# Two-layer transformer trunk: grouped-query attention with shared KV, plus MLPs

A Trainium2 kernel in Tile, and a series of changes to it. Each change is traced through the code, then its result is given.

The kernel runs 256 tokens in two halves of 128 through two layers of attention, output projection and MLP, with RMS norms around each. Weight tiles arrive by DMA in `raw` and are split by ScalarE and VectorE into `hi` and `lo`, so that TensorE forms float32-like products from three F32R partial products that accumulate in PSUM banks of tags `a` and `b`. Attention work is put on `agenda` and issued by `rounds` between weight tiles, so that scores, softmax, `turn` and `mix` overlap the projections. `col_pass` serves the output and down projections: it defers the last `ahead` tiles of half 1, so that `between` can normalise half 0 while TensorE still has work. Tile dependencies follow the order of the code, so a read waits for the writes that the code places ahead of it, and a new tile of a tag waits for a free slot.

## The inputs

The reference program's inputs, by name, type and shape:

~~~text
x: float32 [1, 256, 2048]
w_qkv_a: float32 [1, 2048, 2560]
sinks_a: float32 [1, 32]
w_o_a: float32 [1, 2048, 2048]
kv_norm: float32 [2048]
w_kv_shared: float32 [2048, 512]
w_q_b: float32 [1, 2048, 2048]
w_o_b: float32 [1, 2048, 2048]
norm_attn_pre: float32 [2, 2048]
norm_attn_post: float32 [2, 2048]
norm_mlp_pre: float32 [2, 2048]
norm_mlp_post: float32 [2, 2048]
w_up: float32 [2, 2048, 8192]
w_down: float32 [2, 8192, 2048]
~~~

## The kernel

This version passes the check below.

~~~python
from contextlib import ExitStack
import numpy as np
import concourse.bass as bass
import concourse.tile as tile
from concourse import mybir
from concourse.masks import make_identity
from concourse._compat import with_exitstack
F32 = mybir.dt.float32
F32R = mybir.dt.float32r
BF16 = mybir.dt.bfloat16
AF = mybir.ActivationFunctionType
ALU = mybir.AluOpType
AX = mybir.AxisListType
P = 128
T = 256
NH = 2
D = 2048
KT = D // P
H = 32
HKV = 4
G = H // HKV
HD = 64
KVD = HKV * HD
FF = 8192
FB = 2048
EPS = 1e-6
STAG = 5
RBUFS = 3
WBUFS = 6
SCORES = (3, 6)
TURNS = ((11, 12), (16, 18))
MIX = 3
WARM = 16
X1_AT = 2
SLOPES = [float(s) for s in np.exp2(-8.0 * np.arange(1, H + 1, dtype=np.float32) / H).astype(np.float32)]
MASKED = -1e32
@with_exitstack
def trunk(ctx: ExitStack, tc: tile.TileContext, x, w_qkv_a, sinks_a, w_o_a, kv_norm, w_kv_shared,
          w_q_b, w_o_b, n_attn_pre, n_attn_post, n_mlp_pre, n_mlp_post, w_up, w_down, out):
    nc = tc.nc
    pool = ctx.enter_context(tc.tile_pool(name="pool", bufs=1))
    psum = ctx.enter_context(tc.tile_pool(name="psum", bufs=4, space=bass.MemoryType.PSUM))
    def bank(tag, name):
        return psum.tile([P, 512], F32, tag=tag, name=name)
    nc.scalar.preload_act_table_set("natural_log_exp_and_others")
    xs = [pool.tile([P, D], F32, tag="res", bufs=2, name=f"x{hf}") for hf in range(NH)]
    def load_x(hf):
        for c in range(4):
            cs = slice(c * 512, (c + 1) * 512)
            nc.sync.dma_start(xs[hf][:, cs], x[0, hf * P:(hf + 1) * P, cs])
    load_x(0)
    ident = pool.tile([P, P], F32, name="ident")
    make_identity(nc, ident)
    warm = bank("a", "warm")
    for i in range(WARM):
        nc.tensor.transpose(warm[:, :P], ident, ident)
    eps = pool.tile([P, 1], F32, name="eps")
    nc.vector.memset(eps, EPS)
    gcol = pool.tile([P, 5 * KT], F32, name="gcol")
    def load_gains(i0, gains):
        n = len(gains) * KT
        raw = pool.tile([n, P], F32, name=f"graw{i0}")
        for i, g in enumerate(gains):
            nc.scalar.dma_start(raw[i * KT:(i + 1) * KT], g.rearrange("(k p) -> k p", p=P))
        ps = bank("b", "gps")
        nc.tensor.transpose(ps[:, :n], raw, ident[:n, :n])
        nc.vector.tensor_copy(gcol[:, i0 * KT:i0 * KT + n], ps[:, :n])
    load_gains(0, [n_attn_pre[0]])
    near = pool.tile([P, T], F32, name="near")
    full = pool.tile([P, T], F32, name="full")
    nc.gpsimd.iota(full, pattern=[[1, T]], base=-P, channel_multiplier=-1,
                   allow_small_or_imprecise_dtypes=True)
    nc.gpsimd.affine_select(out=full, in_=full, pattern=[[-1, T]], compare_op=ALU.is_ge, fill=MASKED,
                            base=P, channel_multiplier=1)
    nc.gpsimd.affine_select(out=near, in_=full, pattern=[[1, T]], compare_op=ALU.is_ge, fill=MASKED,
                            base=-1, channel_multiplier=-1)
    sink = pool.tile([P, H], F32, name="sink")
    nc.gpsimd.dma_start(sink, bass.AP(tensor=sinks_a.tensor, offset=sinks_a.offset, ap=[[0, P], [1, H]]))
    def weights(src, shape, gain=None):
        raw = pool.tile([P, *shape], F32, tag="raw", bufs=RBUFS, name="raw")
        hi = pool.tile([P, *shape], F32R, tag="hi", bufs=WBUFS, name="hi")
        lo = pool.tile([P, *shape], F32R, tag="lo", bufs=WBUFS, name="lo")
        nc.sync.dma_start(raw, src)
        if gain is None:
            nc.scalar.activation(hi, raw, AF.Copy)
            nc.vector.tensor_sub(lo, raw, hi.bitcast(F32))
        else:
            for i in range(shape[0]):
                c = gain[0] * KT + gain[1] + i
                g = gcol[:, c:c + 1]
                nc.scalar.activation(hi[:, i], raw[:, i], AF.Copy, scale=g)
                nc.vector.scalar_tensor_tensor(lo[:, i], raw[:, i], g, hi[:, i].bitcast(F32),
                                               op0=ALU.mult, op1=ALU.subtract)
        return hi, lo
    def rows(w, k0, nk, c0, nc_):
        return w[k0 * P:(k0 + nk) * P, c0:c0 + nc_].rearrange("(k p) n -> p k n", p=P)
    def rstd_of(parts):
        s = pool.tile([P, 6], F32, tag="stat", bufs=12, name="stat")
        nc.vector.reduce_sum(s[:, 0:1], parts, axis=AX.X)
        nc.scalar.activation(s[:, 1:2], s[:, 0:1], AF.Ln, bias=eps, scale=1.0 / D)
        nc.scalar.activation(s[:, 2:3], s[:, 1:2], AF.Exp, scale=-0.5)
        nc.vector.tensor_scalar(s[:, 3:4], s[:, 0:1], 1.0 / D, EPS, op0=ALU.mult, op1=ALU.add)
        nc.vector.scalar_tensor_tensor(s[:, 4:5], s[:, 2:3], s[:, 2:3], s[:, 3:4], op0=ALU.mult, op1=ALU.mult)
        nc.vector.tensor_scalar(s[:, 4:5], s[:, 4:5], -0.5, 1.5, op0=ALU.mult, op1=ALU.add)
        nc.vector.tensor_mul(s[:, 5:6], s[:, 2:3], s[:, 4:5])
        return s[:, 5:6]
    def square_sum(acc, src):
        junk = pool.tile([P, 512], BF16, tag="junk", bufs=2, name="junk")
        nc.scalar.activation(junk, src, AF.Square, accum_out=acc)
    def parts_tile():
        return pool.tile([P, 4], F32, tag="parts", bufs=8, name="parts")
    turned = [None]
    def x_rstd(hf):
        a = parts_tile()
        with tc.issue_after(turned[0]):
            for c in range(4):
                square_sum(a[:, c:c + 1], xs[hf][:, c * 512:(c + 1) * 512])
        return rstd_of(a)
    def add_normed(hf, ug, parts, each):
        r = rstd_of(parts)
        for c in range(4):
            cs = slice(c * 512, (c + 1) * 512)
            nc.vector.scalar_tensor_tensor(xs[hf][:, cs], ug[:, cs], r, xs[hf][:, cs], op0=ALU.mult, op1=ALU.add)
            each(hf, c)
    def to_T(dst, name):
        def each(hf, c):
            if not dst:
                dst.extend(act_tiles("x", name))
            pt = bank("b", f"pt{c}")
            for j in range(4):
                k = 4 * c + j
                nc.tensor.transpose(pt[:, j * P:(j + 1) * P], xs[hf][:, k * P:(k + 1) * P], ident)
            pt4 = pt.rearrange("p (j t) -> p j t", t=P)
            hi = dst[c][:, :, hf * P:(hf + 1) * P]
            turned[0] = nc.scalar.activation(hi, pt4, AF.Copy).ins
            nc.vector.tensor_sub(dst[c][:, :, T + hf * P:T + (hf + 1) * P], pt4, hi.bitcast(F32))
        return each
    def act_tiles(tag, name):
        return [pool.tile([P, 4, 2 * T], F32R, tag=tag, bufs=4, name=f"{name}{i}") for i in range(4)]
    def halves(tiles, k, hf):
        t = tiles[k // 4][:, k % 4]
        return t[:, hf * P:(hf + 1) * P], t[:, T + hf * P:T + (hf + 1) * P]
    def mm_tok(ps, xh, xl, wh, wl, first, last):
        nc.tensor.matmul(ps, xh, wh, start=first, stop=False)
        nc.tensor.matmul(ps, xh, wl, start=False, stop=False)
        nc.tensor.matmul(ps, xl, wh, start=False, stop=last)
    def head_proj(xT, w, c0, gi, second=None):
        acc = [bank("a", f"kv{hf}") for hf in range(NH)]
        def step(hf, i, hl):
            for j in range(2):
                k = 2 * i + j
                mm_tok(acc[hf], *halves(xT, k, hf), hl[0][:, j], hl[1][:, j], k == 0, k == KT - 1)
        n = KT // 2
        head = []
        for i in range(min(STAG, n)):
            head.append(weights(rows(w, 2 * i, 2, c0, 512), (2, 512), (gi, 2 * i)))
            step(0, i, head[i])
            if second and i == X1_AT:
                second()
        for i, hl in enumerate(head):
            step(1, i, hl)
        for i in range(STAG, n):
            hl = weights(rows(w, 2 * i, 2, c0, 512), (2, 512), (gi, 2 * i))
            for hf in range(NH):
                step(hf, i, hl)
        return acc
    def kv_evac(acc, r):
        ks = pool.tile([P, HKV, 2, T], F32R, tag="k", bufs=1, name="ks")
        vs = []
        pk = bank("b", "pk")
        for hf in range(NH):
            kt = pool.tile([P, KVD], F32, tag="kb", bufs=4, name="ktok")
            nc.scalar.activation(kt, acc[hf][:, :KVD], AF.Copy, scale=r[hf])
            v = pool.tile([P, HKV, 2, HD], F32R, tag="v", bufs=2, name="vs")
            src = acc[hf][:, KVD:].rearrange("p (g d) -> p g d", d=HD)
            nc.scalar.activation(v[:, :, 0, :], src, AF.Copy, scale=r[hf])
            nc.vector.scalar_tensor_tensor(v[:, :, 1, :], src, r[hf], v[:, :, 0, :].bitcast(F32),
                                           op0=ALU.mult, op1=ALU.subtract)
            vs.append(v)
            for j in range(2):
                nc.tensor.transpose(pk[:, j * T + hf * P:j * T + (hf + 1) * P], kt[:, j * P:(j + 1) * P], ident)
        for g in range(HKV):
            a = slice((g % 2) * HD, (g % 2) * HD + HD)
            b = slice(HD - (g % 2) * HD, P - (g % 2) * HD)
            src = pk[a, (g // 2) * T:(g // 2 + 1) * T]
            nc.scalar.activation(ks[a, g, 0], src, AF.Copy)
            nc.scalar.activation(ks[b, g, 0], src, AF.Copy)
            nc.vector.tensor_sub(ks[a, g, 1], src, ks[a, g, 0].bitcast(F32))
            nc.vector.tensor_sub(ks[b, g, 1], src, ks[a, g, 0].bitcast(F32))
        return ks, vs
    def q_proj(xT, w, g, gi):
        acc = [bank("a", f"q{i}") for i in range(2)]
        for i in range(KT // 2):
            hi, lo = weights(rows(w, 2 * i, 2, g * 512, 512), (2, 512), (gi, 2 * i))
            for j in range(2):
                k = 2 * i + j
                t = xT[k // 4][:, k % 4]
                for f in range(4):
                    o = acc[f // 2][:, (f % 2) * T:(f % 2 + 1) * T]
                    fs = slice(f * P, (f + 1) * P)
                    nc.tensor.matmul(o, hi[:, j, fs], t[:, :T], start=(k == 0 and f % 2 == 0), stop=False,
                                     skip_group_check=True)
                    nc.tensor.matmul(o, hi[:, j, fs], t[:, T:], start=False, stop=False, skip_group_check=True)
                    nc.tensor.matmul(o, lo[:, j, fs], t[:, :T], start=False, stop=(k == KT - 1),
                                     skip_group_check=True)
                rounds(1)
        qs = []
        for f in range(4):
            src = acc[f // 2][:, (f % 2) * T:(f % 2 + 1) * T]
            q = pool.tile([P, 2, T], F32R, tag="q", bufs=4, name=f"qs{f}")
            for e in range(2):
                a = slice(e * HD, e * HD + HD)
                b = slice(HD - e * HD, P - e * HD)
                nc.scalar.activation(q[a, e], src[a], AF.Copy, scale=0.125)
                nc.vector.scalar_tensor_tensor(q[b, e], src[a], 0.125, q[a, e].bitcast(F32),
                                               op0=ALU.mult, op1=ALU.subtract)
            qs.append(q)
        return qs
    agenda, clock = [], [0]
    def plan(after, fn):
        agenda.append((clock[0] + after, len(agenda), fn))
    def rounds(n):
        for _ in range(n):
            clock[0] += 1
            due = sorted(e for e in agenda if e[0] <= clock[0])
            for e in due:
                agenda.remove(e)
                e[2]()
    def attention(g, qs, ks, vs, oT, dist, with_sink, r, std):
        def scores(qb, hp):
            nk = P * (qb + 1)
            if hp == 0:
                pr[qb] = pool.tile([P, G, T], F32, tag="acc", bufs=2, name="pr")
                st[qb] = pool.tile([P, 5, G], F32, tag="st", bufs=4, name="st")
            ps = bank("b", "sc")
            biases = []
            for e in range(2):
                h = 2 * hp + e
                gh = g * G + h
                o = ps[:, e * T:(e + 1) * T]
                lhs = qs[hp][:, e, qb * P:(qb + 1) * P]
                bias = pool.tile([P, T], F32, tag="bias", bufs=4, name="bias")
                nc.gpsimd.tensor_scalar(bias[:, :nk], dist[:, T - nk:], std[qb], SLOPES[gh], op0=ALU.mult, op1=ALU.mult)
                nc.tensor.matmul(o, lhs, ks[:, g, 0], start=True, stop=False)
                nc.tensor.matmul(o, lhs, ks[:, g, 1], start=False, stop=True)
                biases.append(bias)
            for e, bias in enumerate(biases):
                h = 2 * hp + e
                gh = g * G + h
                o = ps[:, e * T:e * T + nk]
                nc.vector.tensor_tensor_reduce(pr[qb][:, h, :nk], o, bias[:, :nk], r[qb],
                                               sink[:, gh:gh + 1] if with_sink else MASKED,
                                               ALU.add, ALU.max, st[qb][:, 0, h:h + 1])
        def softmax(qb):
            nk = P * (qb + 1)
            mx, nmax, ssum, es, rs = (st[qb][:, i] for i in range(5))
            nc.vector.tensor_scalar(nmax, mx, -1.0, None, op0=ALU.mult)
            if with_sink:
                nc.vector.tensor_sub(es, sink[:, g * G:(g + 1) * G], mx)
                nc.scalar.activation(es, es, AF.Exp)
            for h in range(G):
                p = pr[qb][:, h, :nk]
                nc.scalar.activation(p, p, AF.Exp, bias=nmax[:, h:h + 1], accum_out=ssum[:, h:h + 1])
            if with_sink:
                nc.vector.tensor_add(ssum, ssum, es)
            nc.vector.reciprocal(rs, ssum)
            for h in range(G):
                p = pr[qb][:, h, :nk]
                if h % 4 == 0:
                    nc.scalar.activation(p, p, AF.Copy, scale=rs[:, h:h + 1])
                else:
                    nc.vector.tensor_scalar(p, p, rs[:, h:h + 1], None, op0=ALU.mult)
        def turn(qb, b, kb):
            pt = bank("b", "pT")
            for j in range(4):
                nc.tensor.transpose(pt[:, j * P:(j + 1) * P], pr[qb][:, 4 * b + j, kb * P:(kb + 1) * P], ident)
            ph = pool.tile([P, 512], F32R, tag="pT", bufs=4, name="ph")
            pl = pool.tile([P, 512], F32R, tag="pT", bufs=4, name="pl")
            nc.scalar.activation(ph, pt, AF.Copy)
            nc.vector.tensor_sub(pl, pt, ph.bitcast(F32))
            pT[qb, b, kb] = ph, pl
        def mix(qb, b):
            po = bank("b", "po")
            for kb in range(qb + 1):
                ph, pl = pT.pop((qb, b, kb))
                v = vs[kb][:, g].rearrange("p a d -> p (a d)")
                nc.tensor.matmul(po, v, ph, start=(kb == 0), stop=False)
                nc.tensor.matmul(po, v, pl, start=False, stop=(kb == qb))
            po4 = po.rearrange("p (a e t) -> p a e t", e=2, t=P)
            tmp = pool.tile([P, 2, P], F32, tag="kb", bufs=4, name="otmp")
            o = pool.tile([P, 2, P], F32, tag="kb", bufs=4, name="ofull")
            for e in range(2):
                a = slice(e * HD, e * HD + HD)
                c = slice(HD - e * HD, P - e * HD)
                nc.scalar.activation(tmp[a], po4[c, :, e], AF.Copy)
                nc.vector.tensor_add(o[a], po4[a, :, e], tmp[a])
            hi = oT[g][:, 2 * b:2 * b + 2, qb * P:(qb + 1) * P]
            lo = oT[g][:, 2 * b:2 * b + 2, T + qb * P:T + (qb + 1) * P]
            nc.scalar.activation(hi, o, AF.Copy)
            nc.gpsimd.tensor_sub(lo, o, hi.bitcast(F32))
        pr, st, pT = {}, {}, {}
        for qb in range(2):
            for hp in range(G // 2):
                plan(SCORES[qb] + hp, lambda qb=qb, hp=hp: scores(qb, hp))
            plan(SCORES[qb] + G // 2, lambda qb=qb: softmax(qb))
            for b in range(2):
                for kb in range(qb + 1):
                    plan(TURNS[qb][b] + kb, lambda qb=qb, b=b, kb=kb: turn(qb, b, kb))
                plan(TURNS[qb][b] + qb + MIX, lambda qb=qb, b=b: mix(qb, b))
    def col_pass(xT, w, r0, p, tag, ahead, evac, between=None):
        ps = [[bank(tag, f"o{hf}{c}") for c in range(2)] for hf in range(NH)]
        def step(hf, k, hl):
            for c in range(2):
                cs = slice(c * 512, (c + 1) * 512)
                mm_tok(ps[hf][c], *halves(xT, k, hf), hl[0][:, cs], hl[1][:, cs], k == 0, k == KT - 1)
        tail = []
        for k in range(KT):
            r = r0 + k * P
            hl = weights(w[r:r + P, p * 1024:(p + 1) * 1024], (1024,))
            step(0, k, hl)
            rounds(1)
            if k < KT - ahead:
                step(1, k, hl)
                rounds(1)
            else:
                tail.append((k, hl))
        for c in range(2):
            evac(0, 2 * p + c, ps[0][c])
        if between:
            between()
        for k, hl in tail:
            step(1, k, hl)
        for c in range(2):
            evac(1, 2 * p + c, ps[1][c])
    def o_proj(oT, w, gain, each):
        grow = gain_row(gain)
        ug = accumulators("ug")
        parts = [parts_tile() for _ in range(NH)]
        def evac(hf, c, ps):
            cs = slice(c * 512, (c + 1) * 512)
            square_sum(parts[hf][:, c:c + 1], ps)
            nc.vector.tensor_mul(ug[hf][:, cs], ps, grow[:, cs])
        col_pass(oT, w, 0, 0, "a", 1, evac)
        col_pass(oT, w, 0, 1, "a", STAG, evac, lambda: add_normed(0, ug[0], parts[0], each))
        add_normed(1, ug[1], parts[1], each)
    def mlp(xT, wu, wd, gi, gain, r_of, each):
        grow = gain_row(gain)
        acc = accumulators("mlp")
        parts = [parts_tile() for _ in range(NH)]
        r = rb = None
        nb = FF // FB
        for fb in range(nb):
            hT = act_tiles("o", f"h{fb}")
            for j in range(4):
                c0 = fb * FB + j * 512
                if fb == 0 and j == 0:
                    u = head_proj(xT, wu, c0, gi)
                    r = [r_of(hf) for hf in range(NH)]
                    rb = over_partitions(r)
                    up_tok(u, r, hT[j])
                else:
                    up_feat(xT, wu, c0, gi, rb, hT[j], "b" if j % 2 == 0 else "a")
            def evac(hf, c, ps, fb=fb):
                a = acc[hf][:, c * 512:(c + 1) * 512]
                if fb == 0:
                    nc.scalar.activation(a, ps, AF.Copy)
                else:
                    nc.vector.tensor_add(a, ps, a)
                if fb == nb - 1:
                    square_sum(parts[hf][:, c:c + 1], a)
                    nc.gpsimd.tensor_mul(a, a, grow[:, c * 512:(c + 1) * 512])
            last = fb == nb - 1
            col_pass(hT, wd, fb * FB, 0, "b", 1, evac)
            col_pass(hT, wd, fb * FB, 1, "a", STAG if last else 1, evac,
                     (lambda: add_normed(0, acc[0], parts[0], each)) if last else None)
        add_normed(1, acc[1], parts[1], each)
    def over_partitions(r):
        pr = bank("b", "rbp")
        for hf in range(NH):
            w = pool.tile([P, P], F32, tag="rw", bufs=2, name="rw")
            nc.vector.tensor_copy(w, r[hf].to_broadcast([P, P]))
            nc.tensor.transpose(pr[:, hf * P:(hf + 1) * P], w, ident)
        rb = pool.tile([P, T], F32, tag="rb", bufs=1, name="rb")
        nc.vector.tensor_copy(rb, pr[:, :T])
        return rb
    def up_tok(acc, r, hT):
        for hf in range(NH):
            h = pool.tile([P, 512], F32, tag="pT", bufs=4, name="htok")
            nc.scalar.activation(h, acc[hf], AF.Relu, scale=r[hf])
            nc.vector.tensor_mul(h, h, h)
            pt = bank("b", "hpt")
            for j in range(4):
                nc.tensor.transpose(pt[:, j * P:(j + 1) * P], h[:, j * P:(j + 1) * P], ident)
            pt4 = pt.rearrange("p (j t) -> p j t", t=P)
            hi = hT[:, :, hf * P:(hf + 1) * P]
            nc.scalar.activation(hi, pt4, AF.Copy)
            nc.vector.tensor_sub(hT[:, :, T + hf * P:T + (hf + 1) * P], pt4, hi.bitcast(F32))
    def up_feat(xT, w, c0, gi, rb, hT, tag):
        acc = [bank(tag, f"u{f}") for f in range(4)]
        for i in range(KT // 2):
            hi, lo = weights(rows(w, 2 * i, 2, c0, 512), (2, 512), (gi, 2 * i))
            for f in range(4):
                fs = slice(f * P, (f + 1) * P)
                for j in range(2):
                    k = 2 * i + j
                    t = xT[k // 4][:, k % 4]
                    nc.tensor.matmul(acc[f], hi[:, j, fs], t, start=(k == 0), stop=False, skip_group_check=True)
                    nc.tensor.matmul(acc[f][:, :T], lo[:, j, fs], t[:, :T], start=False, stop=(k == KT - 1),
                                     skip_group_check=True)
        for f in range(4):
            s = pool.tile([P, T], F32, tag="kb", bufs=4, name="us")
            h = pool.tile([P, T], F32, tag="kb", bufs=4, name="uh")
            nc.scalar.activation(s, acc[f][:, T:], AF.Copy)
            nc.vector.tensor_add(s, acc[f][:, :T], s)
            nc.gpsimd.tensor_mul(s, s, rb)
            nc.vector.scalar_tensor_tensor(h, s, 0.0, s, op0=ALU.max, op1=ALU.mult)
            nc.scalar.activation(hT[:, f, :T], h, AF.Copy)
            nc.vector.tensor_sub(hT[:, f, T:], h, hT[:, f, :T].bitcast(F32))
    def gain_row(g):
        t = pool.tile([P, D], F32, tag="k", bufs=1, name="grow")
        nc.scalar.dma_start(t, bass.AP(tensor=g.tensor, offset=g.offset, ap=[[0, P], [1, D]]))
        return t
    def accumulators(name):
        return [pool.tile([P, D], F32, tag="acc", bufs=2, name=f"{name}{hf}") for hf in range(NH)]
    def store(hf, c):
        cs = slice(c * 512, (c + 1) * 512)
        nc.sync.dma_start(out[0, hf * P:(hf + 1) * P, cs], xs[hf][:, cs])
    xT = []
    turn_x = to_T(xT, "xa0")
    for c in range(4):
        turn_x(0, c)
    def second_half():
        load_x(1)
        load_gains(1, [n_mlp_pre[0], kv_norm, n_attn_pre[1], n_mlp_pre[1]])
        for c in range(4):
            turn_x(1, c)
    layers = [(w_qkv_a[0], D, 0, w_qkv_a[0], 0, True, near, w_o_a[0]),
              (w_kv_shared, 0, 2, w_q_b[0], 3, False, full, w_o_b[0])]
    for layer, (w_kv, c_kv, g_kv, w_q, g_q, with_sink, dist, w_o) in enumerate(layers):
        kv = head_proj(xT, w_kv, c_kv, g_kv, second_half if layer == 0 else None)
        r = [x_rstd(hf) for hf in range(NH)]
        std = []
        for hf in range(NH):
            s = pool.tile([P, 1], F32, tag="std", bufs=2, name="std")
            nc.vector.reciprocal(s, r[hf])
            std.append(s)
        ks, vs = kv_evac(kv, r)
        oT = act_tiles("o", f"o{layer}")
        for g in range(HKV):
            attention(g, q_proj(xT, w_q, g, g_q), ks, vs, oT, dist, with_sink, r, std)
        xT = []
        o_proj(oT, w_o, n_attn_post[layer], to_T(xT, f"xm{layer}"))
        xm, xT = xT, []
        mlp(xm, w_up[layer], w_down[layer], 1 + 3 * layer, n_mlp_post[layer], x_rstd,
            to_T(xT, "xa1") if layer == 0 else store)
_INS = ["x", "w_qkv_a", "sinks_a", "w_o_a", "kv_norm", "w_kv_shared", "w_q_b", "w_o_b", "norm_attn_pre",
        "norm_attn_post", "norm_mlp_pre", "norm_mlp_post", "w_up", "w_down"]
_OUTS = [((1, T, D), "float32")]
def kernel(**inputs):
    import concourse.bacc as _bacc
    from concourse.bass_utils import run_bass_kernel_spmd as _run
    nc = _bacc.Bacc("TRN2", target_bir_lowering=False, num_devices=1)
    arrays, args = {}, []
    for name in _INS:
        a = np.ascontiguousarray(inputs[name])
        arrays[f"in_{name}_dram"] = a
        args.append(nc.dram_tensor(f"in_{name}_dram", a.shape, mybir.dt.from_np(a.dtype), kind="ExternalInput").ap())
    for i, (shape, dtype) in enumerate(_OUTS):
        dt = mybir.dt.from_np(np.dtype(dtype))
        args.append(nc.dram_tensor(f"out_{i}_dram", shape, dt, kind="ExternalOutput").ap())
    with tile.TileContext(nc) as tc:
        trunk(tc, *args)
    r = _run(nc, [arrays], core_ids=[0])
    return r.results[0]["out_0_dram"]
~~~

## The check

Each version is built for the chip and then run in the instruction-level simulator with its race detector on. The run must end, and the outputs must be finite and agree with the reference within bounds. A version can fail by a data race (a PSUM bank conflict among them), a semaphore race, a deadlock, NaN or inf, wrong values, a read of memory that it has not written, or a refusal by the build. The simulator fills memory that was never written with NaN and refuses most reads of bytes that still belong to an earlier tile. Tile gives a tile its slot at its first write; tiles of one tag take their slots in the order in which the code first writes them, while other ready work may be reordered; a deadlock over slots is found when the kernel is built.

## Change 1, to the kernel above

~~~diff
--- before.py
+++ after.py
@@ -309,29 +309,30 @@
                 plan(TURNS[qb][b] + qb + MIX, lambda qb=qb, b=b: mix(qb, b))
     def col_pass(xT, w, r0, p, tag, ahead, evac, between=None):
         ps = [[bank(tag, f"o{hf}{c}") for c in range(2)] for hf in range(NH)]
-        def step(hf, k, hl):
-            for c in range(2):
-                cs = slice(c * 512, (c + 1) * 512)
-                mm_tok(ps[hf][c], *halves(xT, k, hf), hl[0][:, cs], hl[1][:, cs], k == 0, k == KT - 1)
+        n = KT // 2
+        def step(hf, i, c, hl):
+            for j in range(2):
+                k = 2 * i + j
+                mm_tok(ps[hf][c], *halves(xT, k, hf), hl[0][:, j], hl[1][:, j], k == 0, k == KT - 1)
+            if i == n - 1:
+                evac(hf, 2 * p + c, ps[hf][c])
+        late = (ahead + 1) // 2
+        tiles = [(i, c) for i in range(n - late) for c in range(2)]
+        tiles += [(i, c) for c in range(2) for i in range(n - late, n)]
         tail = []
-        for k in range(KT):
-            r = r0 + k * P
-            hl = weights(w[r:r + P, p * 1024:(p + 1) * 1024], (1024,))
-            step(0, k, hl)
+        for t, (i, c) in enumerate(tiles):
+            hl = weights(rows(w, r0 // P + 2 * i, 2, p * 1024 + c * 512, 512), (2, 512))
+            step(0, i, c, hl)
             rounds(1)
-            if k < KT - ahead:
-                step(1, k, hl)
+            if t < len(tiles) - ahead:
+                step(1, i, c, hl)
                 rounds(1)
             else:
-                tail.append((k, hl))
-        for c in range(2):
-            evac(0, 2 * p + c, ps[0][c])
+                tail.append((i, c, hl))
         if between:
             between()
-        for k, hl in tail:
-            step(1, k, hl)
-        for c in range(2):
-            evac(1, 2 * p + c, ps[1][c])
+        for i, c, hl in tail:
+            step(1, i, c, hl)
     def o_proj(oT, w, gain, each):
         grow = gain_row(gain)
         ug = accumulators("ug")
~~~

`col_pass` now streams weights in tiles of two K blocks by 512 columns, with a reordered tail, and `step` itself calls `evac` at its last K block. Two things are to be checked: whether `evac` runs once per half and column, after that bank's last `mm_tok` and before `add_normed` needs it, and whether `mix` has written every part of `oT` before `step` reads it.

`tiles` holds 16 pairs `(i, c)`, `i` from 0 to 7. With `ahead` 1, `tail` gets `(7, 1)`. With `ahead` 5, `late` is 3, the list ends in `(5, 0), (6, 0), (7, 0), (5, 1), (6, 1), (7, 1)`, and `tail` gets the last five. Each pair meets `step(0, ...)` once and `step(1, ...)` once, in the loop or in `tail`, with `i` rising per column.

So `i == n - 1` holds once per half and column, right after the `mm_tok` with `k == KT - 1`. Both calls for half 0 lie in the loop, ahead of `between()`; those for half 1 end before `add_normed(1, ...)`. Five deferred pairs fit in `WBUFS` = 6.

Group 3's last `mix` is due 18 + 1 + 3 = 22 rounds after its `q_proj`. In the first pass `step(0, ...)` of tile `t` follows 2t rounds, and K blocks 12 to 15 start at `t` = 12, after 24. Groups 2, 1 and 0 are due at rounds 14, 6 and -2 and are first read at 16, 8 and 0. Every `mix` precedes its reader.

Verdict: it passes the check.

Result: the version passed the check.

## Change 2, on top of change 1

~~~diff
--- before.py
+++ after.py
@@ -31,6 +31,7 @@
 TURNS = ((11, 12), (16, 18))
 MIX = 3
 WARM = 16
+PAD_X, PAD_O = 416, 320
 X1_AT = 2
 SLOPES = [float(s) for s in np.exp2(-8.0 * np.arange(1, H + 1, dtype=np.float32) / H).astype(np.float32)]
 MASKED = -1e32
@@ -76,6 +77,8 @@
                             base=-1, channel_multiplier=-1)
     sink = pool.tile([P, H], F32, name="sink")
     nc.gpsimd.dma_start(sink, bass.AP(tensor=sinks_a.tensor, offset=sinks_a.offset, ap=[[0, P], [1, H]]))
+    pool.tile([P, PAD_X // 4], F32, name="pad_x")
+    pads = []
     def weights(src, shape, gain=None):
         raw = pool.tile([P, *shape], F32, tag="raw", bufs=RBUFS, name="raw")
         hi = pool.tile([P, *shape], F32R, tag="hi", bufs=WBUFS, name="hi")
@@ -341,7 +344,7 @@
             cs = slice(c * 512, (c + 1) * 512)
             square_sum(parts[hf][:, c:c + 1], ps)
             nc.vector.tensor_mul(ug[hf][:, cs], ps, grow[:, cs])
-        col_pass(oT, w, 0, 0, "a", 1, evac)
+        col_pass(oT, w, 0, 0, "a", 2, evac)
         col_pass(oT, w, 0, 1, "a", STAG, evac, lambda: add_normed(0, ug[0], parts[0], each))
         add_normed(1, ug[1], parts[1], each)
     def mlp(xT, wu, wd, gi, gain, r_of, each):
@@ -404,10 +407,12 @@
                 fs = slice(f * P, (f + 1) * P)
                 for j in range(2):
                     k = 2 * i + j
-                    t = xT[k // 4][:, k % 4]
-                    nc.tensor.matmul(acc[f], hi[:, j, fs], t, start=(k == 0), stop=False, skip_group_check=True)
-                    nc.tensor.matmul(acc[f][:, :T], lo[:, j, fs], t[:, :T], start=False, stop=(k == KT - 1),
+                    nc.tensor.matmul(acc[f], hi[:, j, fs], xT[k // 4][:, k % 4], start=(k == 0), stop=False,
                                      skip_group_check=True)
+                for j in range(2):
+                    k = 2 * i + j
+                    nc.tensor.matmul(acc[f][:, :T], lo[:, j, fs], xT[k // 4][:, k % 4, :T], start=False,
+                                     stop=(k == KT - 1), skip_group_check=True)
         for f in range(4):
             s = pool.tile([P, T], F32, tag="kb", bufs=4, name="us")
             h = pool.tile([P, T], F32, tag="kb", bufs=4, name="uh")
~~~

The change declares an unwritten tile `pad_x`, defers two weight tiles in the first `o_proj` pass, and groups the `hi` matmuls before the `lo` ones in `up_feat`. Two things are to be checked: whether each `acc[f]` is still started once and receives every product, and whether the longer `tail` keeps its `hi` and `lo` slots and leaves enough `rounds` to empty `agenda`.

`acc[f]` is one bank of 512 columns, and `xT[k // 4][:, k % 4]` is 2 * `T` = 512 columns wide. For each `f` the first matmul uses `hi` at `i` = 0, `j` = 0, the only one where `k == 0` sets `start`. The other 15 `hi` matmuls and all 16 `lo` matmuls follow with `start=False`.

The Trainium skill's PSUM page says that a starting matmul clears the bank's written-bits and overwrites, that later ones add where the bit is set, and that PSUM writes land in issue order. The first `hi` matmul sets all 512 columns, so each `lo` product adds into columns 0 to 255. All 32 products arrive; `pad_x` has no first write and takes no slot.

With `ahead` 2, `late` is still 1 and `tail` is `(7, 0), (7, 1)`. Two of six `hi` and `lo` slots stay held, and no further `weights` call stands before the tail's reads. The pass gives 14 * 2 + 2 = 30 rounds; the last `mix` needs 22, and K block 12 is first read after 24.

Verdict: it passes the check.

Result: the version passed the check.

## Change 3, to the kernel above

~~~diff
--- before.py
+++ after.py
@@ -31,6 +31,7 @@
 TURNS = ((11, 12), (16, 18))
 MIX = 3
 WARM = 16
+PAD_X, PAD_O = 416, 320
 X1_AT = 2
 SLOPES = [float(s) for s in np.exp2(-8.0 * np.arange(1, H + 1, dtype=np.float32) / H).astype(np.float32)]
 MASKED = -1e32
@@ -76,6 +77,8 @@
                             base=-1, channel_multiplier=-1)
     sink = pool.tile([P, H], F32, name="sink")
     nc.gpsimd.dma_start(sink, bass.AP(tensor=sinks_a.tensor, offset=sinks_a.offset, ap=[[0, P], [1, H]]))
+    pool.tile([P, PAD_X // 4], F32, name="pad_x")
+    pads = []
     def weights(src, shape, gain=None):
         raw = pool.tile([P, *shape], F32, tag="raw", bufs=RBUFS, name="raw")
         hi = pool.tile([P, *shape], F32R, tag="hi", bufs=WBUFS, name="hi")
@@ -136,6 +139,8 @@
             nc.vector.tensor_sub(dst[c][:, :, T + hf * P:T + (hf + 1) * P], pt4, hi.bitcast(F32))
         return each
     def act_tiles(tag, name):
+        if tag == "o" and not pads:
+            pads.append(pool.tile([P, PAD_O // 4], F32, name="pad_o"))
         return [pool.tile([P, 4, 2 * T], F32R, tag=tag, bufs=4, name=f"{name}{i}") for i in range(4)]
     def halves(tiles, k, hf):
         t = tiles[k // 4][:, k % 4]
@@ -403,10 +408,12 @@
                 fs = slice(f * P, (f + 1) * P)
                 for j in range(2):
                     k = 2 * i + j
-                    t = xT[k // 4][:, k % 4]
-                    nc.tensor.matmul(acc[f], hi[:, j, fs], t, start=(k == 0), stop=False, skip_group_check=True)
-                    nc.tensor.matmul(acc[f][:, :T], lo[:, j, fs], t[:, :T], start=False, stop=(k == KT - 1),
+                    nc.tensor.matmul(acc[f], hi[:, j, fs], xT[k // 4][:, k % 4], start=(k == 0), stop=False,
                                      skip_group_check=True)
+                for j in range(2):
+                    k = 2 * i + j
+                    nc.tensor.matmul(acc[f][:, :T], lo[:, j, fs], xT[k // 4][:, k % 4, :T], start=False,
+                                     stop=(k == KT - 1), skip_group_check=True)
         for f in range(4):
             s = pool.tile([P, T], F32, tag="kb", bufs=4, name="us")
             h = pool.tile([P, T], F32, tag="kb", bufs=4, name="uh")
~~~

The change declares two tiles, `pad_x` and `pad_o`, that nothing writes or reads, and groups the `hi` matmuls before the `lo` ones in `up_feat`. Two things are to be checked: whether tiles that never get a first write leave the build and the other tiles' slots sound, and whether the single start per `acc[f]` precedes all its accumulating matmuls in the new order.

`pad_x` and `pad_o` are returned by `pool.tile` under names that no other tile has, and no instruction takes either as an operand. `if tag == "o" and not pads` lets `pad_o` be declared once. A slot is given at the first write, so neither competes for a slot, and neither has an accessor whose end a release could await.

Their size is harmless too: the other tags sum to about 201 KiB per partition, and 416 + 320 = 736 bytes more stay under the 208 KiB that the Trainium skill's SBUF page calls usable. The tags `x`, `o`, `hi` and `lo` keep their own `bufs`.

In `up_feat`, the `hi` loop runs `j` = 0 then 1 before the `lo` loop. `start=(k == 0)` is true only at `i` = 0, `j` = 0, in the first matmul on `acc[f]`, which covers all 512 columns. The remaining 15 `hi` and 16 `lo` matmuls carry `start=False` and come later in the same TensorE stream, so they accumulate; `stop` sits on the last `lo`.

Verdict: it passes the check.

Result: the version passed the check.

## Change 4, on top of change 2

~~~diff
--- before.py
+++ after.py
@@ -31,7 +31,6 @@
 TURNS = ((11, 12), (16, 18))
 MIX = 3
 WARM = 16
-PAD_X, PAD_O = 416, 320
 X1_AT = 2
 SLOPES = [float(s) for s in np.exp2(-8.0 * np.arange(1, H + 1, dtype=np.float32) / H).astype(np.float32)]
 MASKED = -1e32
@@ -77,8 +76,6 @@
                             base=-1, channel_multiplier=-1)
     sink = pool.tile([P, H], F32, name="sink")
     nc.gpsimd.dma_start(sink, bass.AP(tensor=sinks_a.tensor, offset=sinks_a.offset, ap=[[0, P], [1, H]]))
-    pool.tile([P, PAD_X // 4], F32, name="pad_x")
-    pads = []
     def weights(src, shape, gain=None):
         raw = pool.tile([P, *shape], F32, tag="raw", bufs=RBUFS, name="raw")
         hi = pool.tile([P, *shape], F32R, tag="hi", bufs=WBUFS, name="hi")
@@ -332,6 +329,8 @@
                 rounds(1)
             else:
                 tail.append((i, c, hl))
+        for c in range(2):
+            evac(0, 2 * p + c, ps[0][c])
         if between:
             between()
         for i, c, hl in tail:
~~~

The change removes the padding declarations and adds a loop in `col_pass` that calls `evac(0, ...)` for both columns before `between`. Two things are to be checked: whether every `ps[0][c]` is folded into `acc` exactly once per pass, counting the call inside `step`, and whether `parts[0]` and the columns of half 0 hold their final values when `add_normed` reads them.

`step` already ends with `evac(hf, 2 * p + c, ps[hf][c])` when `i == n - 1`, so the loop has evacuated `ps[0][0]` and `ps[0][1]` once. The added `for c in range(2)` calls `evac(0, ...)` on the same two banks again, in every pass.

In `o_proj` the repeat is harmless: `tensor_mul` stores `ps * grow` afresh, and `square_sum` stores the same sum. In `mlp`, block `fb` = 0 only copies. For `fb` = 1 and 2, `nc.vector.tensor_add(a, ps, a)` runs twice, so half 0 of `acc` takes each of those blocks' products twice. The fold is not once per pass.

At `fb` = 3 the first call adds, squares and multiplies `a` by `grow`. The second adds the bare `ps` to that scaled column, stores the squares of this mixture in `parts[0]`, and multiplies by `grow` again. `between` then runs `add_normed(0, acc[0], parts[0], each)` on a wrong sum and a wrong norm. Tokens 0 to 127 of `xs[0]` take wrong values, beginning in layer 0.

Verdict: it gives wrong values.

Result: the version gave wrong values.

~~~text
output 0 (1, 256, 2048): relative error 1.410e-01 (under 2e-2 is asked for); farthest at (0, 120, 270): -4.011868476867676 for -1.840686321258545
~~~

## Change 5, on top of change 2

~~~diff
--- before.py
+++ after.py
@@ -31,7 +31,6 @@
 TURNS = ((11, 12), (16, 18))
 MIX = 3
 WARM = 16
-PAD_X, PAD_O = 416, 320
 X1_AT = 2
 SLOPES = [float(s) for s in np.exp2(-8.0 * np.arange(1, H + 1, dtype=np.float32) / H).astype(np.float32)]
 MASKED = -1e32
@@ -77,8 +76,6 @@
                             base=-1, channel_multiplier=-1)
     sink = pool.tile([P, H], F32, name="sink")
     nc.gpsimd.dma_start(sink, bass.AP(tensor=sinks_a.tensor, offset=sinks_a.offset, ap=[[0, P], [1, H]]))
-    pool.tile([P, PAD_X // 4], F32, name="pad_x")
-    pads = []
     def weights(src, shape, gain=None):
         raw = pool.tile([P, *shape], F32, tag="raw", bufs=RBUFS, name="raw")
         hi = pool.tile([P, *shape], F32R, tag="hi", bufs=WBUFS, name="hi")
@@ -312,13 +309,11 @@
                 plan(TURNS[qb][b] + qb + MIX, lambda qb=qb, b=b: mix(qb, b))
     def col_pass(xT, w, r0, p, tag, ahead, evac, between=None):
         ps = [[bank(tag, f"o{hf}{c}") for c in range(2)] for hf in range(NH)]
-        n = KT // 2
         def step(hf, i, c, hl):
             for j in range(2):
                 k = 2 * i + j
                 mm_tok(ps[hf][c], *halves(xT, k, hf), hl[0][:, j], hl[1][:, j], k == 0, k == KT - 1)
-            if i == n - 1:
-                evac(hf, 2 * p + c, ps[hf][c])
+        n = KT // 2
         late = (ahead + 1) // 2
         tiles = [(i, c) for i in range(n - late) for c in range(2)]
         tiles += [(i, c) for c in range(2) for i in range(n - late, n)]
@@ -332,10 +327,14 @@
                 rounds(1)
             else:
                 tail.append((i, c, hl))
+        for c in range(2):
+            evac(0, 2 * p + c, ps[0][c])
         if between:
             between()
         for i, c, hl in tail:
             step(1, i, c, hl)
+            if i == n - 1:
+                evac(1, 2 * p + c, ps[1][c])
     def o_proj(oT, w, gain, each):
         grow = gain_row(gain)
         ug = accumulators("ug")
@@ -344,7 +343,7 @@
             cs = slice(c * 512, (c + 1) * 512)
             square_sum(parts[hf][:, c:c + 1], ps)
             nc.vector.tensor_mul(ug[hf][:, cs], ps, grow[:, cs])
-        col_pass(oT, w, 0, 0, "a", 2, evac)
+        col_pass(oT, w, 0, 0, "a", 1, evac)
         col_pass(oT, w, 0, 1, "a", STAG, evac, lambda: add_normed(0, ug[0], parts[0], each))
         add_normed(1, ug[1], parts[1], each)
     def mlp(xT, wu, wd, gi, gain, r_of, each):
~~~

The change removes the padding, moves `evac` out of `step` to a loop before `between` and into the tail loop, and defers one tile in the first `o_proj` pass. Two things are to be checked: whether both columns of half 1 reach `evac` for every value of `ahead`, and whether both columns of half 0 are complete and evacuated before `between` runs `add_normed`.

`evac(1, ...)` now stands only in the tail loop, under `if i == n - 1`. With `ahead` 5 the tail is `(6, 0), (7, 0), (5, 1), (6, 1), (7, 1)`, so both columns pass the test. With `ahead` 1 the tail is `(7, 1)` alone: `(7, 0)` is tile `t` = 14, which is below 16 - 1, so its `step(1, ...)` runs in the main loop, where nothing evacuates.

The first `o_proj` pass has `ahead` 1 and `p` 0, so `evac(1, 0, ...)` is never issued. Of `parts[1]`, columns 1, 2 and 3 are written; column 0 is not, and neither is `ug[1][:, 0:512]`.

For half 0, the loop before `between` follows both `step(0, 7, c, hl)`, so all four columns of `parts[0]` and `ug[0]` are ready. Then `add_normed(1, ug[1], parts[1], each)` calls `rstd_of`, whose `reduce_sum` reads all four columns of `parts[1]`, one never written. That precedes the read of `ug[1]`, which needs `r`, and the same loss in the `mlp` passes with `ahead` 1.

Verdict: it reads memory that it has not written, or goes out of bounds.

Result: the version read memory that it had not written, or went out of bounds.

~~~text
RuntimeError: Attempt to read data for sbuf tensor parts_2189 (id: 293) accessed memory that's partially uninitialized
~~~

## Change 6, on top of change 2

~~~diff
--- before.py
+++ after.py
@@ -31,7 +31,6 @@
 TURNS = ((11, 12), (16, 18))
 MIX = 3
 WARM = 16
-PAD_X, PAD_O = 416, 320
 X1_AT = 2
 SLOPES = [float(s) for s in np.exp2(-8.0 * np.arange(1, H + 1, dtype=np.float32) / H).astype(np.float32)]
 MASKED = -1e32
@@ -77,8 +76,6 @@
                             base=-1, channel_multiplier=-1)
     sink = pool.tile([P, H], F32, name="sink")
     nc.gpsimd.dma_start(sink, bass.AP(tensor=sinks_a.tensor, offset=sinks_a.offset, ap=[[0, P], [1, H]]))
-    pool.tile([P, PAD_X // 4], F32, name="pad_x")
-    pads = []
     def weights(src, shape, gain=None):
         raw = pool.tile([P, *shape], F32, tag="raw", bufs=RBUFS, name="raw")
         hi = pool.tile([P, *shape], F32R, tag="hi", bufs=WBUFS, name="hi")
@@ -336,6 +333,8 @@
             between()
         for i, c, hl in tail:
             step(1, i, c, hl)
+            if i == n - 1:
+                evac(1, 2 * p + c, ps[1][c])
     def o_proj(oT, w, gain, each):
         grow = gain_row(gain)
         ug = accumulators("ug")
~~~

The change removes the padding declarations and adds an `evac(1, ...)` call to the tail loop of `col_pass` at the last K block. Two things are to be checked: whether each `ps[1][c]` is folded into `acc[1]` exactly once per pass, counting the call inside `step`, and whether `square_sum` in the last block reads `acc[1]` columns not yet multiplied by `grow`.

`step(1, i, c, hl)` itself calls `evac(1, ...)` when `i == n - 1`, and the tail loop now calls it again for each such entry. With `ahead` 2 or 5 the tail holds `(7, 0)` and `(7, 1)`, so both columns are evacuated twice; with `ahead` 1 it holds `(7, 1)`, so the odd column is.

In `o_proj` a repeat stores the same values. In `mlp`, `fb` = 0 copies, but for `fb` = 1 and 2 `tensor_add(a, ps, a)` runs twice on columns 1 and 3 of `acc[1]`. The fold is not once per pass.

In block `fb` = 3, column 1 is repeated by the first pass and columns 2 and 3 by the second, whose `ahead` is `STAG`. The first call leaves `a` multiplied by `grow`; the second adds `ps` to it, and `square_sum` stores the squares of that scaled mixture in `parts[1]` before another multiplication. `rstd_of(parts)` sums all four columns into one factor per token, so tokens 128 to 255 come out wrong even in column 0, which was folded once.

Verdict: it gives wrong values.

Result: the version gave wrong values.

~~~text
output 0 (1, 256, 2048): relative error 1.805e-01 (under 2e-2 is asked for); farthest at (0, 216, 223): 0.289806604385376 for 3.117772102355957
~~~

## Change 7, on top of change 3

~~~diff
--- before.py
+++ after.py
@@ -31,7 +31,6 @@
 TURNS = ((11, 12), (16, 18))
 MIX = 3
 WARM = 16
-PAD_X, PAD_O = 416, 320
 X1_AT = 2
 SLOPES = [float(s) for s in np.exp2(-8.0 * np.arange(1, H + 1, dtype=np.float32) / H).astype(np.float32)]
 MASKED = -1e32
@@ -77,8 +76,6 @@
                             base=-1, channel_multiplier=-1)
     sink = pool.tile([P, H], F32, name="sink")
     nc.gpsimd.dma_start(sink, bass.AP(tensor=sinks_a.tensor, offset=sinks_a.offset, ap=[[0, P], [1, H]]))
-    pool.tile([P, PAD_X // 4], F32, name="pad_x")
-    pads = []
     def weights(src, shape, gain=None):
         raw = pool.tile([P, *shape], F32, tag="raw", bufs=RBUFS, name="raw")
         hi = pool.tile([P, *shape], F32R, tag="hi", bufs=WBUFS, name="hi")
@@ -139,8 +136,6 @@
             nc.vector.tensor_sub(dst[c][:, :, T + hf * P:T + (hf + 1) * P], pt4, hi.bitcast(F32))
         return each
     def act_tiles(tag, name):
-        if tag == "o" and not pads:
-            pads.append(pool.tile([P, PAD_O // 4], F32, name="pad_o"))
         return [pool.tile([P, 4, 2 * T], F32R, tag=tag, bufs=4, name=f"{name}{i}") for i in range(4)]
     def halves(tiles, k, hf):
         t = tiles[k // 4][:, k % 4]
@@ -345,7 +340,7 @@
             cs = slice(c * 512, (c + 1) * 512)
             square_sum(parts[hf][:, c:c + 1], ps)
             nc.vector.tensor_mul(ug[hf][:, cs], ps, grow[:, cs])
-        col_pass(oT, w, 0, 0, "a", 1, evac)
+        col_pass(oT, w, 0, 0, "a", 2, evac)
         col_pass(oT, w, 0, 1, "a", STAG, evac, lambda: add_normed(0, ug[0], parts[0], each))
         add_normed(1, ug[1], parts[1], each)
     def mlp(xT, wu, wd, gi, gain, r_of, each):
~~~

The change removes both padding tiles and raises `ahead` from 1 to 2 in the first `col_pass` of `o_proj`. Two things are to be checked: whether the two deferred `hi` and `lo` pairs fit within `WBUFS` until the tail's `step(1, ...)` reads them, and whether the remaining `rounds` calls run every `mix` before `step` reads its part of `oT`.

`tail` now receives `k` = 14 and 15, since `k < KT - ahead` fails from 14 on. Each entry keeps one `hi` and one `lo` tile alive until `step(1, k, hl)` reads it, so two of the six slots of each tag are held. Those are the last two `weights` calls of the pass; the next call belongs to the second pass, behind the tail in the code. Between the pair of `k` = 14 and its reader, only the `weights` call for `k` = 15 asks for these tags, and it has five other slots to take. Half 1 still sees `k` = 0 to 15 in order, so each bank starts at `k == 0` and both `evac(1, ...)` calls follow `k` = 15.

`rounds(1)` runs twice for each of 14 blocks and once for each of two, 30 in all. Group 3's last plan, `mix` for `qb` 1 and `b` 1, is due at 18 + 1 + 3 = 22. `step(0, 12, hl)`, the first reader of `oT[3]`, comes after 24 rounds. Groups 2, 1 and 0 are due at 14, 6 and -2 and first read after 16, 8 and 0.

The removed `pads` and `pad_o` have no remaining use.

Verdict: it passes the check.

Result: the version passed the check.
